# A change to a kernel

A Trainium2 kernel in raw Bass. Each change is traced through the code before it is run; then its result is given, and at the end why.

## The inputs

From the reference program:

~~~python
D_MODEL = 1024
BATCH = 1
SEQ = 1024
DEPTH = 2
DEC_BATCH = 8
DEC_SEQ = 16
PAST_LEN = 128
CHUNK = 64
Q_BLOCK = 128
N_MIXERS = 2
N_MLA = (DEPTH + 1) // 2
N_SB = DEPTH // 2
MLA_HEADS = 8
MLA_NOPE = 128
MLA_ROPE = 64
MLA_V = 128
MLA_Q_LORA = 512
MLA_KV_LORA = 256
MLA_IN = MLA_Q_LORA + MLA_KV_LORA + MLA_ROPE
ROPE_THETA = 10000.0
SB_HEADS = 16
SB_HEAD_DIM = 64
SB_WIDTH = SB_HEADS * SB_HEAD_DIM
D_FF = 4 * D_MODEL
EPS = 1e-6
kernel_name = 'hybrid_mla_stickbreaking_streaming_step'
_drawn_inputs = setup_inputs
def setup_inputs(seed: int = 0) -> dict:
    key = jax.random.key(seed)
    ks = jax.random.split(key, 24)
    f32 = jnp.float32
    def w(k, shape, fan_in):
        return jax.random.normal(k, shape, f32) * (fan_in ** -0.5)
    def gain(k, shape):
        return 1.0 + 0.1 * jax.random.normal(k, shape, f32)
    return {
        'x_prompt': jax.random.normal(ks[0], (BATCH, SEQ, D_MODEL), f32),
        'x_sample': jax.random.normal(ks[1], (DEC_BATCH, DEC_SEQ, D_MODEL), f32),
        'cache_mla_ckv': jax.random.normal(ks[2], (N_MLA, DEC_BATCH, PAST_LEN, MLA_KV_LORA), f32),
        'cache_mla_krope': jax.random.normal(ks[3], (N_MLA, DEC_BATCH, PAST_LEN, MLA_ROPE), f32),
        'cache_sb_k': jax.random.normal(ks[4], (N_SB, DEC_BATCH, PAST_LEN, SB_HEADS, SB_HEAD_DIM), f32),
        'cache_sb_v': jax.random.normal(ks[5], (N_SB, DEC_BATCH, PAST_LEN, SB_HEADS, SB_HEAD_DIM), f32),
        'norm_mix': gain(ks[6], (DEPTH, D_MODEL)),
        'norm_mlp': gain(ks[7], (DEPTH, D_MODEL)),
        'norm_final': gain(ks[8], (D_MODEL,)),
        'mla_w_in': w(ks[9], (N_MLA, D_MODEL, MLA_IN), D_MODEL),
        'mla_g_q': gain(ks[10], (N_MLA, MLA_Q_LORA)),
        'mla_w_qb': w(ks[11], (N_MLA, MLA_Q_LORA, MLA_HEADS * (MLA_NOPE + MLA_ROPE)), MLA_Q_LORA),
        'mla_g_kv': gain(ks[12], (N_MLA, MLA_KV_LORA)),
        'mla_w_kvb': w(ks[13], (N_MLA, MLA_KV_LORA, MLA_HEADS * (MLA_NOPE + MLA_V)), MLA_KV_LORA),
        'mla_w_o': w(ks[14], (N_MLA, MLA_HEADS * MLA_V, D_MODEL), MLA_HEADS * MLA_V),
        'sb_w_in': w(ks[15], (N_SB, D_MODEL, 3 * SB_WIDTH), D_MODEL),
        'sb_w_o': w(ks[16], (N_SB, SB_WIDTH, D_MODEL), SB_WIDTH),
        'mlp_w_up': w(ks[17], (DEPTH, D_MODEL, D_FF), D_MODEL),
        'mlp_w_down': w(ks[18], (DEPTH, D_FF, D_MODEL), D_FF),
    }
def setup_inputs(seed=0):
    import zlib
    import numpy as np
    out = dict(_drawn_inputs(seed))
    spreads = {}
    factors = {'mla_g_q': 3.319}
    for name, (base, spread) in spreads.items():
        noise = np.random.default_rng([zlib.crc32(name.encode()), seed]).standard_normal(out[name].shape)
        drawn = base * np.exp(spread * noise) if base else spread * noise
        out[name] = __import__('jax').numpy.asarray(drawn.astype(out[name].dtype))
    for name, factor in factors.items():
        out[name] = (out[name] * factor).astype(out[name].dtype)
    return out
~~~

## The kernel

This version passes the check below. Parts that the changes do not touch are left out, as marked.

~~~python
from contextlib import ExitStack
import numpy as np
import concourse.bass as bass
from concourse import mybir
F32 = mybir.dt.float32
F32R = mybir.dt.float32r
BF16 = mybir.dt.bfloat16
ACT = mybir.ActivationFunctionType
ALU = mybir.AluOpType
AX = mybir.AxisListType
P = 128
D_MODEL = 1024
# ... lines 13 to 16 left out
NT = NPT + 1
TOK = NT * P
HEADS, NOPE, ROPE, VDIM = 8, 128, 64, 128
# ... lines 20 to 22 left out
SB_HEADS, SB_DIM = 16, 64
# ... lines 24 to 47 left out
    def wait(self, engine, count):
        engine.wait_ge(self.sem, count + self.credit)
def mla_input_stage(nc, io, scratch):
    with nc.cleanup_on_exit(), ExitStack() as ctx:
        def sb(name, shape, dt=F32):
            return ctx.enter_context(nc.sbuf_tensor(name, shape, dt))
# ... lines 54 to 81 left out
        half = sb("a_half", [P, 1])
# ... lines 83 to 95 left out
        w_lo = [s["a_w_lo_pool"], s["a_w_lo_dve"]]
# ... lines 97 to 145 left out
            for t in range(NT + 2):
                if t + 2 < NT:
                    load_x(t + 2)
                if t < NT:
                    store(t)
                if t >= 2:
                    store_q(t - 2)
            for u in range(2):
                uses = (NT + 1 - u) // 2
                sp.wait_ge(s[f"a_st{u}"], 32 * uses)
                sp.wait_ge(s[f"a_stq{u}"], 16 * uses)
        @block.scalar
        def _(act):
            def squares(t):
                act.wait_ge(s[f"a_x{t % 2}"], 16 * (t // 2 + 1))
                if t >= 1:
                    act.wait_ge(s["a_sq"], t)
                act.activation(square_junk[:], x_in[t % 2][:], ACT.Square,
                               accum_out=sums[:, t, 0:1]).then_inc(s["a_sq"], 1)
            def h_hi(t):
                for b in range(2):
                    act.wait_ge(s["a_xt"], 2 * t + b + 1)
                    if t >= 2:
                        act.wait_ge(s["a_a2"], t - 1)
                    act.copy(h_t[t % 2][0][:, 4 * b:4 * b + 4, :], xt[:, b, :].rearrange(
                        "p (k c) -> p k c", k=4)).then_inc(s["a_h_hi"], 1)
            def latents_hi(t):
                act.wait_ge(s["a_cqt"], t + 1)
                act.copy(cqT[0][:, :, t * P:(t + 1) * P],
                         cqt.rearrange("p (k c) -> p k c", k=QT)).then_inc(s["a_cq_hi"], 1)
                act.wait_ge(s["a_ckt"], t + 1)
                act.copy(ckvT[0][:, :, t * P:(t + 1) * P],
                         ckt[:, 0:CT * P].rearrange("p (k c) -> p k c", k=CT)).then_inc(s["a_ck_hi"], 1)
                act.copy(krT[0][:, t * P:(t + 1) * P], ckt[:, CT * P:CT * P + P]).then_inc(s["a_ck_hi"], 1)
            def q_rope_hi(t, b):
                act.wait_ge(s["a_qrt"], 2 * t + b + 1)
                if t >= 2:
                    act.wait_ge(s[f"a_stq{t % 2}"], 16 * (t // 2))
                act.copy(qr_stack[t % 2][:, 4 * b:4 * b + 4, :], qrt.rearrange(
                    "p (k c) -> p k c", k=4)).then_inc(s["a_qrt_hi"], 1)
            def weights_hi(n):
                act.wait_ge(w_arrived[n], 16)
# ... lines 188 to 196 stand in the diff
            for t in range(NT + 2):
                if t + 1 < NT:
                    h_hi(t + 1)
                if t + 2 < NT:
                    squares(t + 2)
                if t < NT:
                    act.wait_ge(s["a_a1"], t + 1)
                    act.wait_ge(s["a_sq"], min(t + 3, NT))
                    if t >= 1:
                        act.wait_ge(s["a_kv_sq"], t)
                    act.activation(square_junk[:, 0:Q_LORA], a1, ACT.Square,
                                   accum_out=sums[:, t, 1:2]).then_inc(s["a_cq_sq"], 1)
                if t >= 2:
                    q_rope_hi(t - 2, 0)
                if 1 <= t <= NT:
                    latents_hi(t - 1)
                if t < NT:
                    act.wait_ge(s["a_a2"], t + 1)
                    act.wait_ge(s["a_cq_sq"], t + 1)
                    act.activation(square_junk[:, 0:KV_LORA], a2[:, 0:KV_LORA], ACT.Square,
                                   accum_out=sums[:, t, 2:3]).then_inc(s["a_kv_sq"], 1)
                if t >= 2:
                    q_rope_hi(t - 2, 1)
        @block.gpsimd
        def _(pool):
            pool.memset(half[:], -0.5).then_inc(s["a_half"], 1)
            pool.wait_ge(s["a_half"], 1)
            def inverse_rms(t, kind, n, squared, mean, done):
                pool.wait_ge(s[squared], t + 1)
                pool.tensor_scalar(means[:, t, kind:kind + 1], sums[:, t, kind:kind + 1], 1.0 / n, EPS,
                                   ALU.mult, ALU.add).then_inc(s[mean], 1)
                pool.wait_ge(s[mean], t + 1)
                pool.tensor_tensor(rs[:, t, kind:kind + 1], means[:, t, kind:kind + 1], half[:],
                                   ALU.pow).then_inc(s[done], 1)
            def weights_rest(n):
                pool.wait_ge(s["a_w_hi"], n + 1)
                raw, hi, lo = pieces[n]
                pool.tensor_tensor(lo, raw, f32(hi), ALU.subtract).then_inc(w_lo[0], 1)
            inverse_rms(0, 0, D_MODEL, "a_sq", "a_mean", "a_rs")
            weights_rest(0)
            weights_rest(2)
            inverse_rms(1, 0, D_MODEL, "a_sq", "a_mean", "a_rs")
# ... lines 239 to 246 left out
        def _(dve):
# ... lines 248 to 250 left out
                    dve.wait_ge(s["a_xt"], 2 * t)
                dve.scalar_tensor_tensor(out=xn[:], in0=x_in[t % 2][:], scalar=rs[:, t, 0:1],
                                         in1=gain_x[:], op0=ALU.mult, op1=ALU.mult).then_inc(s["a_xn"], 1)
            def h_lo(t):
                for b in range(2):
                    dve.wait_ge(s["a_h_hi"], 2 * t + b + 1)
                    dst = [h_t[t % 2][i][:, 4 * b:4 * b + 4, :] for i in range(2)]
                    dve.tensor_tensor(dst[1], xt[:, b, :].rearrange("p (k c) -> p k c", k=4),
                                      f32(dst[0]), ALU.subtract).then_inc(s["a_h_lo"], 1)
            def latents_lo(t):
                cols = slice(t * P, (t + 1) * P)
                dve.wait_ge(s["a_cq_hi"], t + 1)
                dve.tensor_tensor(cqT[1][:, :, cols], cqt.rearrange("p (k c) -> p k c", k=QT),
                                  f32(cqT[0][:, :, cols]), ALU.subtract).then_inc(s["a_cq_lo"], 1)
                dve.wait_ge(s["a_ck_hi"], 2 * (t + 1))
                dve.tensor_tensor(ckvT[1][:, :, cols], ckt[:, 0:CT * P].rearrange("p (k c) -> p k c", k=CT),
                                  f32(ckvT[0][:, :, cols]), ALU.subtract).then_inc(s["a_ck_lo"], 1)
                dve.tensor_tensor(krT[1][:, cols], ckt[:, CT * P:CT * P + P],
                                  f32(krT[0][:, cols]), ALU.subtract).then_inc(s["a_ck_lo"], 1)
            def rotate(out, parts, src, heads, t, mul_sem, done_sem, waits):
                for sem, v in waits:
                    dve.wait_ge(s[sem], v)
                table = [x[:, t:t + 1, :].rearrange("p o (i c) -> p o i c", i=2).broadcast_to(
                    [P, heads, 2, ROPE // 2]) for x in (cos_t[:], sin_t[:])]
                view = [x.rearrange("p (h i c) -> p h i c", h=heads, i=2) for x in (*parts, src)]
                dve.tensor_tensor(view[0], view[2], table[0], ALU.mult).then_inc(s[mul_sem], 1)
                dve.tensor_tensor(view[1], swap_halves(src, heads), table[1],
                                  ALU.mult).then_inc(s[mul_sem], 1)
                dve.wait_ge(s[mul_sem], 2 * (t + 1))
                twice = [x.rearrange("p (h o c) -> p h o c", h=heads, o=1).broadcast_to(
                    [P, heads, 2, ROPE]) for x in parts]
                dve.tensor_tensor(out.rearrange("p (h i c) -> p h i c", h=heads, i=2), *twice,
                                  ALU.add).then_inc(s[done_sem], 1)
            def q_rope_lo(t, b):
                dve.wait_ge(s["a_qrt_hi"], 2 * t + b + 1)
                low = qr_stack[t % 2][ROPE:P, 4 * b:4 * b + 4, :]
                dve.tensor_tensor(low, qrt[ROPE:P, :].rearrange("p (k c) -> p k c", k=4),
                                  f32(low), ALU.subtract).then_inc(s["a_qrt_lo"], 1)
            def weights_rest(n):
                dve.wait_ge(s["a_w_hi"], n + 1)
                raw, hi, lo = pieces[n]
                dve.tensor_tensor(lo, raw, f32(hi), ALU.subtract).then_inc(w_lo[1], 1)
# ... lines 293 to 300 stand in the diff
            dve.wait_ge(s["a_const"], 16 * N_CONST)
            for t in range(NT + 2):
                if t + 1 < NT:
                    h_lo(t + 1)
                if t + 2 < NT:
                    normalise_x(t + 2)
                if t < NT:
                    dve.wait_ge(s["a_cq_rs"], t + 1)
                    if t >= 1:
                        dve.wait_ge(s["a_cqt"], t)
                    dve.scalar_tensor_tensor(out=cq[:], in0=a1, scalar=rs[:, t, 1:2], in1=gain_q[:],
                                             op0=ALU.mult, op1=ALU.mult).then_inc(s["a_cq"], 1)
                if t >= 2:
                    q_rope_lo(t - 2, 0)
                if 1 <= t <= NT:
                    latents_lo(t - 1)
                if t < NT:
                    dve.wait_ge(s["a_kv_rs"], t + 1)
                    if t >= 2:
                        dve.wait_ge(s[f"a_st{t % 2}"], 32 * (t // 2))
                        dve.wait_ge(s["a_ckt"], t - 1)
                    dve.scalar_tensor_tensor(out=ckv[t % 2][:], in0=a2[:, 0:KV_LORA],
                                             scalar=rs[:, t, 2:3], in1=gain_kv[:],
                                             op0=ALU.mult, op1=ALU.mult).then_inc(s["a_ckv"], 1)
                    waits = [("a_kr", t)] if t >= 1 else []
                    rotate(kr[t % 2][:], (kr_cos[:], kr_sin[:]), a2[:, KV_LORA:KV_LORA + ROPE], 1, t,
                           "a_kr_mul", "a_kr", waits)
                if t >= 2:
                    q_rope_lo(t - 2, 1)
                if 1 <= t <= NT:
                    waits = [("a_qr", t)]
                    if t >= 2:
                        waits += [("a_qrot", t - 1), ("a_qrt", 2 * (t - 1))]
                    rotate(qr[:], (qr_cos[:], qr_sin[:]), qrp, HEADS, t - 1, "a_qr_mul", "a_qrot", waits)
        @block.tensor
        def _(pe):
            def transpose_x(t):
                pe.wait_ge(s["a_xn"], t + 1)
                for b in range(2):
                    if t >= 1:
                        pe.wait_ge(s["a_h_lo"], 2 * (t - 1) + b + 1)
                    for k in range(4):
# ... lines 343 to 373 left out
            def project(t, out, c0, c1, done, emptied):
# ... lines 375 to 377 left out
                for k in range(KT):
                    if t == 0:
                        pe.wait_ge(w_lo[k % 2], k // 2 + 1)
# ... lines 381 to 385 left out
            for t in range(NT + 2):
# ... lines 387 to 398 left out
                if t == 1:
                    for w in w_lo:
# ... lines 401 to 422 left out
def mla_attention_stage(nc, io, scratch):
    PAIRS = HEADS // 2
# ... lines 425 to 428 left out
    TAIL = {13: (0, 1), 14: (2, 3), 15: (4, 5, 6, 7), 16: (8, 9)}
    with nc.cleanup_on_exit(), ExitStack() as ctx:
        def sb(name, shape, dt=F32):
            return ctx.enter_context(nc.sbuf_tensor(name, shape, dt))
# ... lines 433 to 450 left out
        w_hi, w_lo = signal("b_w_hi"), signal("b_w_lo")
# ... lines 452 to 466 left out
        def pairs(engine, body):
            with engine.Fori(0, PAIRS - 1) as i:
                body(i, False)
            body(PAIRS - 1, True)
        block = ctx.enter_context(nc.Block())
        @block.sync
        def _(sp):
# ... lines 474 to 492 left out
            w_lo.wait(sp, 2)
            load_weights(1)
            def body(i, more_weights, more_pairs):
                for g in range(GROUPS - 1):
                    store(i, g)
                if more_weights:
                    w_lo.wait(sp, 2 * (i + 2))
# ... lines 500 to 504 left out
            with sp.Fori(0, PAIRS - 2) as i:
                body(i, True, True)
            body(PAIRS - 2, False, True)
            body(PAIRS - 1, False, False)
            for x in o_out:
                x.wait(sp, 16 * PAIRS * GROUPS // 2)
        @block.scalar
        def _(act):
# ... lines 513 to 529 left out
            def weights_hi(i):
                wq_in.wait(act, 32 * (i + 1))
                act.copy(wq[0][:], wq_raw[:]).then_inc(w_hi.sem, 1)
                wkv_in.wait(act, 16 * (i + 1))
                act.copy(wkv[0][:], wkv_raw[:]).then_inc(w_hi.sem, 1)
            def body(i, last):
# ... lines 536 to 562 left out
                for n in range(STEPS):
                    if n + 2 < STEPS:
                        exponential(n + 2)
                    if n == WEIGHTS_AT and not last:
                        weights_hi(i + 1)
# ... lines 568 to 570 left out
                    for m in TAIL.get(n, ()) if not last else ():
                        project_hi(i + 1, m)
                output(GROUPS - 1)
                for m in TAIL[STEPS] if not last else ():
                    project_hi(i + 1, m)
            weights_hi(0)
# ... lines 577 to 580 left out
        def _(dve):
# ... lines 582 to 603 left out
            def weights_lo(i):
                w_hi.wait(dve, 2 * i + 1)
                dve.tensor_tensor(wq[1][:], wq_raw[:], f32(wq[0][:]), ALU.subtract).then_inc(w_lo.sem, 1)
                w_hi.wait(dve, 2 * i + 2)
                dve.tensor_tensor(wkv[1][:], wkv_raw[:], f32(wkv[0][:]), ALU.subtract).then_inc(w_lo.sem, 1)
            def body(i, last):
# ... lines 610 to 641 left out
                for n in range(STEPS):
# ... lines 643 to 649 left out
                    for m in TAIL.get(n, ()) if not last else ():
                        project_lo(i + 1, m)
                for m in TAIL[STEPS] if not last else ():
# ... lines 653 to 658 left out
        def _(pe):
# ... lines 660 to 685 left out
            def body(i, is_last):
# ... lines 687 to 692 left out
                        out = score[n % 2][:, at:at + width]
                        keys = slice(key, key + width)
                        product(pe, out, [x[:, a, tile] for x in qn], [x[:, a, keys] for x in kn], True, False)
                        pe.matmul(out, qr[:, a, tile], krT[0][:, keys], start=False, stop=False)
                        last_chunk = (at, width, key) == chunks[-1]
                        last = pe.matmul(out, qr[:, a, tile], krT[1][:, keys], start=False, stop=not last_chunk)
                    end = first + used
                    last = pe.matmul(score[n % 2][:, end - P:end], io["ident16"][:], io["chunk_mask"][:],
                                     start=False, stop=True)
                    last.then_inc(s_done.sem, 1)
                def transposes(n):
                    normed.wait(pe, STEPS * i + n + 1)
                    for j, task in enumerate(transpose_tasks(n)):
                        m = tasks_before(n) + j
                        t_lo.wait(pe, T_TASKS * i + m - 2)
                        for c, (k, _) in enumerate(task):
                            last = pe.transpose(task_bank(m)[:, c * P:(c + 1) * P],
                                                prob[n % 3][:, k * P:(k + 1) * P], ident[:])
                        last.then_inc(t_done.sem, 1)
                def values(g):
                    a, last_q = g // 4, 2 * (g % 4) + 1
                    t_lo.wait(pe, T_TASKS * i + tasks_before(2 * g + 2))
                    o_done.wait(pe, GROUPS * i + g)
                    order = [(last_q, 0)] + [(k, k + 1) for k in range(last_q)]
                    for k, slot in order:
                        last = product(pe, bank[:, 7, 0:GQ],
                                       [x[:, k, a * VDIM:(a + 1) * VDIM] for x in v],
                                       [x[:, slot, :] for x in pt[g % 2]], k == last_q, k == last_q - 1)
                    last.then_inc(pv_done.sem, 1)
                proj_lo.wait(pe, PROJ * i + QK)
                qr_in.wait(pe, 16 * (i + 1))
                scores(0)
                scores(1)
                t_lo.wait(pe, T_TASKS * i)
                for n in range(QK, PROJ):
                    project(i, n)
                proj_lo.wait(pe, PROJ * (i + 1))
                zero_done.wait(pe, 4)
                scores(2)
                for n in range(STEPS):
                    if n + 3 < STEPS:
                        scores(n + 3)
# ... lines 735 to 742 stand in the diff
                for m in TAIL[STEPS] if not is_last else ():
                    project(i + 1, m)
            w_lo.wait(pe, 2)
            for n in range(QK):
                project(0, n, True)
            pairs(pe, body)
def mla_sample_stage(nc, io, scratch):
    assert (PAST + DEC_SEQ - 1) // CHUNK <= PAST // CHUNK
    with nc.cleanup_on_exit(), ExitStack() as ctx:
        def sb(name, shape, dt=F32):
            return ctx.enter_context(nc.sbuf_tensor(name, shape, dt))
        def signal(name, credit=0):
            return Signal(nc, name, credit)
        w_kvb = sb("c_wkvb", [P, CT, HEADS, NOPE + VDIM])
        wkT = sb("c_wkT", [P, HEADS, CT, P])
        cache_c = sb("c_cache_c", [P, DEC_BATCH, KV_LORA])
        cache_r = sb("c_cache_r", [P, DEC_BATCH, 2, ROPE])
        new_c = sb("c_new_c", [DEC_SEQ, DEC_BATCH, KV_LORA])
        qr_in = sb("c_qr_in", [P, HEADS, P])
        qr = sb("c_qr", [P, DEC_BATCH, HEADS, DEC_SEQ])
        qa = sb("c_qa", [P, CT, DEC_BATCH, HEADS, DEC_SEQ])
        keysT = [sb(f"c_keysT{u}", [P, CT + 1, KEYS]) for u in range(2)]
        prob = [sb(f"c_p{u}", [P, KEYS]) for u in range(2)]
        pT = [sb(f"c_pT{u}", [P, 2, P]) for u in range(2)]
        latent = sb("c_latent", [P, CT, HEADS, P])
        o_all = sb("c_o", [P, HEADS, P])
        stat = sb("c_stat", [P, DEC_BATCH, 4])
        bank = ctx.enter_context(nc.psum_tensor("c_ps", [P, 8, 512], F32))
        q_smp, ckvT, krT, ident = io["q_smp"], io["ckvT"], io["krT"], io["ident"]
        SMP = slice(SEQ, TOK)
        w_in, cache_in, qr_loaded, qr_ready = (signal(f"c_{n}") for n in ("w", "cache", "qrl", "qrr"))
        wt_done, wt_out, qa_done, qa_out = (signal(f"c_{n}") for n in ("wt", "wto", "qad", "qao"))
        kt_done, kt_past, kt_new = (signal(f"c_{n}") for n in ("kt", "ktp", "ktn"))
        s_done, nmax, nbias, exp_done = (signal(f"c_{n}") for n in ("s", "nm", "nb", "e"))
        recip, normed, t_done, t_out = (signal(f"c_{n}") for n in ("rc", "nd", "t", "to"))
        pv_done, lat_out, o_done, o_out, stored = (signal(f"c_{n}") for n in ("pv", "lo", "o", "oo", "st"))
        block = ctx.enter_context(nc.Block())
        @block.sync
        def _(sp):
            sp.dma_start(w_kvb[:].rearrange("p k h c -> p k (h c)"),
                         io["mla_w_kvb"][0].rearrange("(k p) n -> p k n", p=P)).then_inc(w_in.sem, 16)
            sp.dma_start(qr_in[:], scratch["qr"][:, :, SMP].rearrange("h p c -> p h c")).then_inc(
# ... lines 785 to 835 left out
        def _(dve):
# ... lines 837 to 839 left out
            def new_keys(b):
# ... lines 841 to 843 left out
                dve.tensor_tensor(keysT[b % 2][:, 0:CT, PAST:KEYS], f32(ckvT[0][:, :, cols]),
                                  f32(ckvT[1][:, :, cols]), ALU.add).then_inc(kt_new.sem, 1)
                dve.tensor_tensor(keysT[b % 2][:, CT, PAST:KEYS], f32(krT[0][:, cols]),
                                  f32(krT[1][:, cols]), ALU.add).then_inc(kt_new.sem, 1)
# ... lines 848 to 929 left out
class NormToFeatures:
    def __init__(self, nc, ctx, name, x, gain, xn, junk, h_t, bank, ident):
# ... lines 932 to 934 left out
        self.half = ctx.enter_context(nc.sbuf_tensor(f"{name}_half", [P, 1], F32))
        self.squared, self.mean, self.rs, self.normed, self.turned, self.hi, self.lo, self.half_set = (
            Signal(nc, f"{name}_{n}") for n in ("sq", "mean", "rs", "xn", "xt", "hi", "lo", "half"))
# ... lines 938 to 942 left out
    def pool_start(self, pool):
        pool.memset(self.half[:], -0.5).then_inc(self.half_set.sem, 1)
        self.half_set.wait(pool, 1)
    def pool_inverse_rms(self, pool, t):
        self.squared.wait(pool, t + 1)
        pool.tensor_scalar(self.stat[:, t, 1:2], self.stat[:, t, 0:1], 1.0 / D_MODEL, EPS,
                           ALU.mult, ALU.add).then_inc(self.mean.sem, 1)
        self.mean.wait(pool, t + 1)
        pool.tensor_tensor(self.stat[:, t, 2:3], self.stat[:, t, 1:2], self.half[:],
                           ALU.pow).then_inc(self.rs.sem, 1)
    def dve_scale(self, dve, t, stored=None):
        self.rs.wait(dve, t + 1)
        if t >= 2 and stored:
            stored[t % 2].wait(dve, 16 * (t // 2))
        elif t >= 2:
            self.turned.wait(dve, 2 * (t - 1))
        dve.scalar_tensor_tensor(out=self.xn[t % 2][:], in0=self.x[:, t, :], scalar=self.stat[:, t, 2:3],
                                 in1=self.gain[:], op0=ALU.mult, op1=ALU.mult).then_inc(self.normed.sem, 1)
    def pe_transposes(self, pe, t):
        self.normed.wait(pe, t + 1)
        for b in range(2):
            if t >= 2:
                self.lo.wait(pe, 2 * (t - 2) + b + 1)
            for c in range(4):
                k = 4 * b + c
                last = pe.transpose(self.bank[:, 2 * (t % 2) + b, c * P:(c + 1) * P],
                                    self.xn[t % 2][:, k * P:(k + 1) * P], self.ident[:])
            last.then_inc(self.turned.sem, 1)
    def _bank(self, t, b):
        return self.bank[:, 2 * (t % 2) + b, :].rearrange("p (k c) -> p k c", k=4)
    def act_hi(self, act, t):
        for b in range(2):
            self.turned.wait(act, 2 * t + b + 1)
            act.copy(self.h_t[0][:, 4 * b:4 * b + 4, t * P:(t + 1) * P], self._bank(t, b)).then_inc(
                self.hi.sem, 1)
    def dve_lo(self, dve, t):
        for b in range(2):
            self.hi.wait(dve, 2 * t + b + 1)
            hi, lo = (h[:, 4 * b:4 * b + 4, t * P:(t + 1) * P] for h in self.h_t)
            dve.tensor_tensor(lo, self._bank(t, b), f32(hi), ALU.subtract).then_inc(self.lo.sem, 1)
def tokens_split(nc, ctx, name):
    hi = ctx.enter_context(nc.sbuf_tensor(f"{name}_h", [P, KT, TOK], F32R))
    with nc.sbuf_tensor(f"{name}_raw", [P, KT, TOK], F32) as raw:
        pass
    return raw, (hi, ctx.enter_context(nc.sbuf_tensor(f"{name}_l", [P, KT, TOK], F32R)))
def output_and_mlp_stage(nc, io, scratch, layer, w_o, load_x, tokens, next_gain):
# ... lines 989 to 992 left out
    HALVES = 2
    DOWN = NT * HALVES
    O_PIECES = ((0, 1), (1, 3), (3, 6), (6, 9))
    x = io["x"]
    with nc.cleanup_on_exit(), ExitStack() as ctx:
        name = f"m{layer}"
        def sb(n, shape, dt=F32, stack=ctx):
            return stack.enter_context(nc.sbuf_tensor(f"{name}_{n}", shape, dt))
# ... lines 1001 to 1027 left out
        norm = NormToFeatures(nc, ctx, f"{name}n", x, gain, xn, junk, h_t, bank, io["ident"])
# ... lines 1029 to 1032 left out
        w_hi, w_lo = signal("whi"), [signal("wlo_pool"), signal("wlo_dve")]
# ... lines 1034 to 1038 left out
        added = signal("add", 3)
# ... lines 1040 to 1057 left out
            if load_x:
                sp.dma_start(x[:, 0:NPT, :], io["x_prompt"][0].rearrange("(t p) d -> p t d", p=P)).then_inc(
                    x_in.sem, 16)
                sp.dma_start(x[:, NPT, :], io["x_sample"].rearrange("b s d -> (b s) d")).then_inc(x_in.sem, 16)
            sp.dma_start(gain[:], io["norm_mlp"][layer:layer + 1, :].broadcast_to([P, D_MODEL])).then_inc(
                gain_in.sem, 16)
            for g in range(2, len(O_PIECES)):
                load_outputs(g)
            up_rows = io["mlp_w_up"][layer].rearrange("(k p) f -> p k f", p=P)
            down_rows = io["mlp_w_down"][layer].rearrange("(f p) d -> f p d", p=P)
            def body(c, last):
                for j in range(CH):
                    up_lo.wait(sp, CH * c + j)
                    sp.dma_start(up_raw[:], up_rows[:, :, bass.ds((CH * c + j) * P, P)]).then_inc(up_in.sem, 16)
                    dn_lo.wait(sp, CH * c + j)
                    sp.dma_start(dn_raw[:], down_rows[CH * c + j]).then_inc(dn_in.sem, 16)
                if not last:
                    return
                up_done.wait(sp, 12 * c + 9)
                sp.dma_start(gain_2[:], next_gain.broadcast_to([P, D_MODEL])).then_inc(gain_in.sem, 16)
                if final:
                    for t in range(NT):
                        norm_2.normed.wait(sp, t + 1)
                        rows = io["y_prompt"][0, t * P:(t + 1) * P, :] if t < NPT else \
                            io["y_sample"].rearrange("b s d -> (b s) d")
                        sp.dma_start(rows, xn[t % 2][:]).then_inc(y_out[t % 2].sem, 16)
                    for u in range(2):
                        y_out[u].wait(sp, 16 * ((NT + 1 - u) // 2))
            chunks(sp, body)
        @block.scalar
        def _(act):
            relu_done.start(act)
            def output_hi(t):
                g = [a <= t < b for a, b in O_PIECES].index(True)
                cols = slice(t * P, (t + 1) * P)
                o_in[g].wait(act, 16)
                act.copy(h_t[0][:, :, cols], o_raw[:, :, cols]).then_inc(o_hi.sem, 1)
            for k in range(KT):
                w_in[k].wait(act, 16)
                act.copy(w_o_t[k][1][0][:], w_o_t[k][0][:]).then_inc(w_hi.sem, 1)
                if k == 0:
                    output_hi(0)
# ... lines 1100 to 1110 stand in the diff
                    up_in.wait(act, 16 * (CH * c + j + 1))
                    up_done.wait(act, 3 * (CH * c + j) - 3)
                    act.copy(w_up[j % 2][0][:], up_raw[:]).then_inc(up_hi.sem, 1)
                up_split(0)
                up_split(1)
                for j in range(CH):
                    dn_in.wait(act, 16 * (CH * c + j + 1))
                    dn_done.wait(act, DOWN + DOWN * c)
                    act.copy(w_dn[j][0][:], dn_raw[:]).then_inc(dn_hi.sem, 1)
                    for g in range(3):
                        n = 3 * j + g
                        up_done.wait(act, 12 * c + n + 1)
                        sq_done.wait(act, 12 * c + n - 1)
                        act.activation(relu[n % 2][:], bank[:, (n + 2) % 4, 0:GROUP], ACT.Relu).then_inc(
                            relu_done.sem, 1)
                        relu_done.wait(act, 12 * c + n + 1)
                        act.activation(u_t[0][:, j, g * GROUP:(g + 1) * GROUP], relu[n % 2][:],
                                       ACT.Square).then_inc(u_hi.sem, 1)
                    if j + 2 < CH:
                        up_split(j + 2)
                if not last:
                    return
                for t in range(NT + 1):
                    if t < NT:
                        added.wait(act, DOWN + DOWN * c + HALVES * (t + 1))
                        norm_2.act_squares(act, t)
                    if t >= 1 and not final:
                        norm_2.act_hi(act, t - 1)
            chunks(act, body)
        @block.gpsimd
        def _(pool):
            up_lo.start(pool)
            dn_lo.start(pool)
            norm.pool_start(pool)
            norm_2.pool_start(pool)
            for k in range(0, KT, 2):
                w_hi.wait(pool, k + 1)
                raw, (hi, lo) = w_o_t[k]
                pool.tensor_tensor(lo[:], raw[:], f32(hi[:]), ALU.subtract).then_inc(w_lo[0].sem, 1)
            for t in range(NT):
                norm.pool_inverse_rms(pool, t)
            def body(c, last):
                def up_rest(j):
                    up_hi.wait(pool, CH * c + j + 1)
                    pool.tensor_tensor(w_up[j % 2][1][:], up_raw[:], f32(w_up[j % 2][0][:]),
                                       ALU.subtract).then_inc(up_lo.sem, 1)
                up_rest(0)
                up_rest(1)
                for j in range(CH):
                    dn_hi.wait(pool, CH * c + j + 1)
                    pool.tensor_tensor(w_dn[j][1][:], dn_raw[:], f32(w_dn[j][0][:]), ALU.subtract).then_inc(
                        dn_lo.sem, 1)
                    if j + 2 < CH:
                        up_rest(j + 2)
                if last:
                    for t in range(NT):
                        norm_2.pool_inverse_rms(pool, t)
            chunks(pool, body)
        @block.vector
        def _(dve):
            added.start(dve)
            u_lo.start(dve)
            sq_done.start(dve)
            def add(t, half, count):
                n = HALVES * t + half
                dn_done.wait(dve, count + n + 1)
                cols = slice(half * 512, (half + 1) * 512)
                dve.tensor_tensor(x[:, t, cols], bank[:, 4 + n % 3, :], x[:, t, cols], ALU.add).then_inc(
                    added.sem, 1)
            def output_lo(t):
                o_hi.wait(dve, t + 1)
                hi, lo = (h[:, :, t * P:(t + 1) * P] for h in h_t)
                dve.tensor_tensor(lo, o_raw[:, :, t * P:(t + 1) * P], f32(hi), ALU.subtract).then_inc(o_lo.sem, 1)
            output_lo(0)
            for k in range(1, KT, 2):
                w_hi.wait(dve, k + 1)
                raw, (hi, lo) = w_o_t[k]
                dve.tensor_tensor(lo[:], raw[:], f32(hi[:]), ALU.subtract).then_inc(w_lo[1].sem, 1)
            output_lo(1)
            output_lo(2)
# ... lines 1191 to 1206 stand in the diff
                    cols = slice(g * GROUP, (g + 1) * GROUP)
                    relu_done.wait(dve, 12 * c + n + 1)
                    u_lo.wait(dve, 12 * c + n - 1)
                    dve.tensor_tensor(sq[n % 2][:], relu[n % 2][:], relu[n % 2][:], ALU.mult).then_inc(
                        sq_done.sem, 1)
                    u_hi.wait(dve, 12 * c + n + 1)
                    sq_done.wait(dve, 12 * c + n + 1)
                    dve.tensor_tensor(u_t[1][:, j, cols], sq[n % 2][:], f32(u_t[0][:, j, cols]),
                                      ALU.subtract).then_inc(u_lo.sem, 1)
                if last:
                    gain_in.wait(dve, 32)
                for t in range(NT + 2 if last else NT):
                    if t < NT:
                        for half in range(HALVES):
                            add(t, half, DOWN + DOWN * c)
                    if last and 1 <= t <= NT:
                        norm_2.dve_scale(dve, t - 1, y_out if final else None)
                    if last and t >= 2 and not final:
                        norm_2.dve_lo(dve, t - 2)
            chunks(dve, body)
        @block.tensor
        def _(pe):
            up_done.start(pe)
            dn_done.start(pe)
            def down(t, half, w, weights, count, ready=None):
                n = HALVES * t + half
                added.wait(pe, count + n - 2)
                for j, d in enumerate(weights):
                    if ready:
                        ready(j)
                    last = product(pe, bank[:, 4 + n % 3, :], [u[:, j, t * P:(t + 1) * P] for u in w],
                                   [m[:, half * 512:(half + 1) * 512] for m in d], j == 0,
                                   j == len(weights) - 1)
                last.then_inc(dn_done.sem, 1)
            for t in range(NT):
                o_lo.wait(pe, t + 1)
# ... lines 1243 to 1251 stand in the diff
                    j, g = n // 3, n % 3
                    relu_done.wait(pe, 12 * c + n - 3)
                    up_lo.wait(pe, CH * c + j + 1)
                    if j == 0:
                        norm.lo.wait(pe, 2 * (NT if g == 2 else NT - 1))
                    for k in range(KT):
                        done = product(pe, bank[:, (n + 2) % 4, 0:GROUP], [w[:, k, :] for w in w_up[j % 2]],
                                       [h[:, k, g * GROUP:(g + 1) * GROUP] for h in h_t], k == 0, k == KT - 1)
                    done.then_inc(up_done.sem, 1)
                dn_lo.wait(pe, CH * (c + 1))
                for t in range(NT):
                    u_lo.wait(pe, 12 * c + 9 + t // 3 + 1)
                    for half in range(HALVES):
                        down(t, half, u_t, w_dn, DOWN + DOWN * c)
                    if last and not final and t >= 2:
                        if t == 2:
                            relu_done.wait(pe, 12 * (c + 1))
                        norm_2.pe_transposes(pe, t - 2)
                if last and not final:
                    norm_2.pe_transposes(pe, NT - 2)
                    norm_2.pe_transposes(pe, NT - 1)
            chunks(pe, body)
def sb_input_stage(nc, io, scratch, h_t):
    WIDTH = 512
    GROUPS_W = 3 * D_MODEL // WIDTH
    PIECES = 4
    with nc.cleanup_on_exit(), ExitStack() as ctx:
        def sb(name, shape, dt=F32):
            return ctx.enter_context(nc.sbuf_tensor(name, shape, dt))
        def signal(name, credit=0):
            return Signal(nc, name, credit)
        w = []
        for u in range(2 * PIECES):
            hi = sb(f"d_w{u}h", [P, 2, WIDTH], F32R)
            with nc.sbuf_tensor(f"d_w{u}raw", [P, 2, WIDTH], F32) as raw:
                pass
            w.append((raw, hi, sb(f"d_w{u}l", [P, 2, WIDTH], F32R)))
        stage = [sb(f"d_out{u}", [P, WIDTH]) for u in range(3)]
        bank = ctx.enter_context(nc.psum_tensor("d_ps", [P, 8, 512], F32))
        w_in = [signal(f"d_w_in{u}") for u in range(2 * PIECES)]
        w_hi, w_lo = signal("d_w_hi"), [signal("d_wlo_dve"), signal("d_wlo_pool")]
        done, copied, stored = signal("d_done"), signal("d_copied"), [signal(f"d_st{u}") for u in range(3)]
# ... lines 1294 to 1324 left out
        def _(act):
            def weights_hi(n):
                w_in[n % (2 * PIECES)].wait(act, 16 * (n // (2 * PIECES) + 1))
                raw, hi, _ = w[n % (2 * PIECES)]
                act.copy(hi[:], raw[:]).then_inc(w_hi.sem, 1)
            for n in range(PIECES):
                weights_hi(n)
            for n in range(TASKS):
                g, t = n // NT, n % NT
                if t >= NT - PIECES and g + 1 < GROUPS_W:
                    weights_hi((g + 1) * PIECES + t - (NT - PIECES))
# ... lines 1336 to 1339 left out
        def weights_rest(engine, n):
            w_hi.wait(engine, n + 1)
            raw, hi, lo = w[n % (2 * PIECES)]
            engine.tensor_tensor(lo[:], raw[:], f32(hi[:]), ALU.subtract).then_inc(w_lo[n % 2].sem, 1)
# ... lines 1344 to 1352 left out
        def _(pe):
            for n in range(TASKS):
# ... lines 1355 to 1357 left out
                for k in range(KT):
                    if t == 0 and k % 2 == 0:
                        piece = g * PIECES + k // 2
                        w_lo[piece % 2].wait(pe, piece // 2 + 1)
# ... lines 1362 to 1365 left out
class SbSchedule:
    PAIRS = SB_HEADS // 2
    PAIR_STEPS = 2 * NPT
    STEPS = 2 * PAIR_STEPS
    PREPARE_TASKS = [(kind, a, 4 * half, 4) for kind in range(2) for a in range(2) for half in range(2)]
# ... lines 1371 to 1392 left out
    def before(cls, n, last=False):
        return sum(len(cls.tasks(m, last)) for m in range(n))
def sb_attention_stage(nc, io, scratch):
    S = SbSchedule
    BODIES = S.PAIRS // 2
    TASKS = S.before(S.STEPS)
    with nc.cleanup_on_exit(), ExitStack() as ctx:
        def sb(name, shape, dt=F32):
            return ctx.enter_context(nc.sbuf_tensor(name, shape, dt))
# ... lines 1402 to 1566 left out
        def _(dve):
# ... lines 1568 to 1577 left out
            def scan(i, n):
# ... lines 1579 to 1581 left out
                dve.tensor_tensor_scan(rest[n % 2][:, SEQ - used:SEQ][:, ::-1], keep[n % 2][:, 0:used][:, ::-1],
                                       zero[:].broadcast_to([P, used]), 1.0, ALU.mult, ALU.add).then_inc(
# ... lines 1584 to 1693 left out
def sb_sample_stage(nc, io, scratch):
    PAIRS = SB_HEADS // 2
    HALF = PAIRS // 2
    STEPS = 2 * DEC_BATCH
    ROWS = 2 * DEC_SEQ
    with nc.cleanup_on_exit(), ExitStack() as ctx:
        def sb(name, shape, dt=F32):
            return ctx.enter_context(nc.sbuf_tensor(name, shape, dt))
        def signal(name, credit=0):
            return Signal(nc, name, credit)
        q_tok = sb("f_q_tok", [P, PAIRS, P])
        k_tok = sb("f_k_tok", [P, PAIRS, P])
        cache_k = sb("f_ck", [P, DEC_BATCH, PAIRS, P])
        cache_v = sb("f_cv", [P, DEC_BATCH, PAIRS, P])
        new_v = sb("f_nv", [DEC_SEQ, DEC_BATCH, PAIRS, P])
        q_z = sb("f_qz", [P, DEC_BATCH, PAIRS, P])
        new_kT = sb("f_nkT", [P, PAIRS, P])
        keysT = [sb(f"f_kT{u}", [P, PAIRS, KEYS]) for u in range(2)]
# ... lines 1712 to 1715 left out
        o_all = sb("f_o", [P, PAIRS, P])
# ... lines 1717 to 1788 left out
        def _(dve):
# ... lines 1790 to 1804 left out
            def output(n):
                b, half = n // 2, n % 2
                pv_done.wait(dve, n + 1)
                for a in range(2):
                    rows = slice(a * SB_DIM, (a + 1) * SB_DIM)
                    dve.tensor_copy(
                        o_all[rows, half * HALF:(half + 1) * HALF, b * DEC_SEQ:(b + 1) * DEC_SEQ],
# ... lines 1812 to 1814 left out
            for n in range(STEPS):
# ... lines 1816 to 1821 left out
                dve.tensor_tensor_scan(rest[n % 2][:, 0:KEYS][:, ::-1], keep[n % 2][:][:, ::-1],
                                       zero[:].broadcast_to([P, KEYS]), 1.0, ALU.mult, ALU.add).then_inc(
# ... lines 1824 to 1832 left out
        def _(pe):
# ... lines 1834 to 1852 left out
            def scores(n):
                b, half = n // 2, n % 2
                kt_past.wait(pe, 2 * b + half + 1)
# ... lines 1856 to 1859 left out
                for c in range(HALF):
                    pair = half * HALF + c
# ... lines 1862 to 1871 left out
            def values(n):
                b, half = n // 2, n % 2
# ... lines 1874 to 1876 left out
                for c in range(HALF):
                    pair, cols = half * HALF + c, slice(c * ROWS, (c + 1) * ROWS)
# ... lines 1879 to 1897 left out
def build(nc, io):
    with ExitStack() as ctx:
        def sb(name, shape, dt=F32):
            return ctx.enter_context(nc.sbuf_tensor(name, shape, dt))
# ... lines 1902 to 1937 left out
def shape_constants():
    half = ROPE // 2
# ... lines 1940 to 1944 left out
    def by_tile(a, b):
        both = np.concatenate([a, b], axis=1).reshape(NT, P, 2 * half)
# ... lines 1947 to 1971 left out
~~~

## The check

Each version is built for the chip and then run in the instruction-level simulator with its race detector on. The run must end, and the outputs must be finite and agree with the reference within bounds. A version can fail by a data race, a semaphore race, a deadlock, NaN or inf, wrong values, a read of memory that it has not written, or a refusal by the build. The simulator fills memory that was never written with NaN and refuses most reads of bytes that still belong to an earlier tile.

## Change 1, to the kernel above

~~~diff
--- before.py
+++ after.py
@@ -188,9 +188,11 @@
                 raw, hi, _ = pieces[n]
                 act.copy(hi, raw).then_inc(s["a_w_hi"], 1)
             squares(0)
-            for n in range(4):
+            for n in range(2):
                 weights_hi(n)
             h_hi(0)
+            for n in range(2, 4):
+                weights_hi(n)
             squares(1)
             for n in range(4, NW):
                 weights_hi(n)
@@ -293,8 +295,8 @@
             dve.wait_ge(s["a_gain"], 16)
             normalise_x(0)
             weights_rest(1)
+            h_lo(0)
             weights_rest(3)
-            h_lo(0)
             normalise_x(1)
             for n in range(5, NW, 2):
                 weights_rest(n)
@@ -735,8 +737,8 @@
                     transposes(n)
                     if n % 2 == 0 and n >= 2:
                         values(n // 2 - 1)
-                    if n == min(TAIL):
-                        w_lo.wait(pe, 2 * (i + 2) if not is_last else 2 * PAIRS)
+                    if n == min(TAIL) and not is_last:
+                        w_lo.wait(pe, 2 * (i + 2))
                     for m in TAIL.get(n, ()) if not is_last else ():
                         project(i + 1, m)
                 values(GROUPS - 1)
@@ -1100,11 +1102,11 @@
             for t in range(1, NT):
                 output_hi(t)
             for t in range(NT + 1):
+                if t >= 1:
+                    norm.act_hi(act, t - 1)
                 if t < NT:
                     added.wait(act, HALVES * (t + 1))
                     norm.act_squares(act, t)
-                if t >= 1:
-                    norm.act_hi(act, t - 1)
             norm.turned.wait(act, 2 * NT)
             def body(c, last):
                 def up_split(j):
@@ -1191,16 +1193,15 @@
             if load_x:
                 x_in.wait(dve, 32)
             gain_in.wait(dve, 16)
-            for t in range(NT + 2):
-                if t < NT:
-                    for half in range(HALVES):
-                        add(t, half, 0)
+            for t in range(NT):
+                for half in range(HALVES):
+                    add(t, half, 0)
+                    if half == 0 and t >= 1:
+                        norm.dve_lo(dve, t - 1)
+                norm.dve_scale(dve, t)
                 if t + 3 < NT:
                     output_lo(t + 3)
-                if 1 <= t <= NT:
-                    norm.dve_scale(dve, t - 1)
-                if t >= 2:
-                    norm.dve_lo(dve, t - 2)
+            norm.dve_lo(dve, NT - 1)
             def body(c, last):
                 for n in range(12):
                     j, g = n // 3, n % 3
@@ -1243,9 +1244,8 @@
                 for half in range(HALVES):
                     down(t, half, h_t, [w for _, w in w_o_t], 0,
                          (lambda k: w_lo[k % 2].wait(pe, k // 2 + 1)) if t == half == 0 else None)
-                if t >= 2:
-                    norm.pe_transposes(pe, t - 2)
-            norm.pe_transposes(pe, NT - 2)
+                    if half == 0 and t >= 1:
+                        norm.pe_transposes(pe, t - 1)
             norm.pe_transposes(pe, NT - 1)
             def body(c, last):
                 for n in range(12):
~~~

### Trace

**Step 1, the hunks.**
(a) `mla_input_stage`, scalar: `h_hi(0)` moves between `weights_hi(1)` and `weights_hi(2)`. It touches `xt`, `h_t[0][0]`, `a_h_hi`, `a_w_hi`.
(b) Same stage, vector: `h_lo(0)` moves before `weights_rest(3)`. It touches `h_t[0][1]`, `a_h_lo`, `w_lo[1]`.
(c) `mla_attention_stage`, tensor: the last pair drops `w_lo.wait(pe, 2 * PAIRS)`.
(d) `output_and_mlp_stage`, scalar: `act_hi(t-1)` now precedes `act_squares(t)`.
(e) Same stage, vector: `dve_lo(t-1)` sits between the two adds of tile t, `dve_scale(t)` follows them, `output_lo(t+3)` comes after, and `dve_lo(NT-1)` closes. It touches `x`, `xn`, `h_t[1]` and banks 0 to 6.
(f) Same stage, tensor: `pe_transposes(t-1)` sits between `down(t,0)` and `down(t,1)`, and one transpose remains after the loop.

**Step 2, hunks (a) and (b): can the start cycle?**
The scalar queue runs squares(0), w0, w1, h_hi(0), w2, w3, squares(1). `h_hi(0)` waits `a_xt` 1 and 2, which need `transpose_x(0)` and so `a_xn` 1. `normalise_x(0)` is first on the vector queue and needs the pool's `inverse_rms(0)`, which needs only `a_sq` 1. Nothing in that chain needs w2 or w3.
The pool then does `weights_rest(0)` (`a_w_hi` 1) and `weights_rest(2)` (`a_w_hi` 3). The latter now comes after h_hi(0), which is reached. `inverse_rms(1)` needs `a_sq` 2 from squares(1), behind w3.
The vector queue runs rest(1) (`a_w_hi` 2), h_lo(0) (`a_h_hi` 1, 2), rest(3) (`a_w_hi` 4), normalise_x(1). Every wait points at something earlier in this order.
The tensor lines 387 to 398 are left out. A projection of tile 0 consumes `h_t[0]`, so transpose 0 has to come first there.

**Step 3, hunks (a) and (b): data.**
Do counts still name the same work? `a_w_hi` rises as pieces 0, 1, 2, 3 in order. `a_h_hi` still has h_hi(0) first. `w_lo[1]` counts piece 1 then piece 3, and `a_h_lo` counts its two halves. In `h_lo` the vector read of `xt[:, b]` follows the scalar read of the same half through `a_h_hi`, so the two engines do not meet in that half. The moved instructions write different tensors from the weight pieces. No wait in view used their former adjacency, since PE waits both `w_lo` semaphores explicitly.

**Step 4, hunk (c): is a needed wait lost?**
PAIRS is 4. Pair i=2 is not last, and waits `w_lo` for 2*(2+2)=8 at n=13. The last pair waited for 2*4=8 at the same place, already met on the same queue, and it projects nothing for a next pair (`if not is_last`). The wait was a repeat, so neither weights nor semaphore cleanup lose an edge.

**Step 5, hunks (d) to (f): run the first tiles.**
NT is 9, since TOK is NT*128 over 1024 prompt and 128 sample tokens. `added` has credit 3, so `added.wait(pe, n-2)` means n-2 real adds.
Tile 0: PE down n=0, n=1 (banks 4, 5). DVE adds both. Scalar squares(0) waits `added` 2. Pool gives `rs` 1. DVE `dve_scale(0)` writes `xn[0]`, `normed` 1, then `output_lo(3)`, whose `output_hi(3)` precedes the scalar loop.
Tile 1: PE down n=2 (bank 6, 0 adds needed), then transposes(0) on `normed` 1 into banks 0 and 1, `turned` 2. DVE add n=2, then `dve_lo(0)` waits `hi` 1, 2. Scalar t=1 does `act_hi(0)` first, on `turned` 1, 2. PE down n=3 into bank 4 needs one real add. DVE add n=3, and scalar squares(1) waits four adds. That lets `dve_scale(1)` write `xn[1]`.
With the old scalar order, squares(1) would precede act_hi(0) and block on add n=3, which stands behind dve_lo(0). The new order in (d) avoids exactly this.

**Step 6, a middle tile, t=4.**
PE: `o_lo` 5 comes from `output_lo(4)` in DVE trip 1. down n=8 needs 6 adds, done in trip 2. transposes(3) needs `normed` 4 (trip 3) and `lo` 2*(3-2)+b+1 = 3, 4, from dve_lo(1) in trip 2. Then down n=9 needs 7 adds, that is add n=6 of trip 3.
DVE: add n=8 on `dn_done`, dve_lo(3) on `hi` 7, 8, add n=9, then `dve_scale(4)` on `rs` 5 and `turned` 6. `turned` 6 means tiles 0 to 2 are transposed, so `xn[0]` is free.
Scalar: act_hi(3) waits `turned` 7, 8, then squares(4) waits 10 adds. All reached.

**Step 7, does the feature write hit outputs still being multiplied?**
`act_hi(3)` overwrites `h_t[0]` columns of tile 3, which both `down(3, ...)` calls read. Those precede transposes(3) on PE, and the Trainium skill's TensorE page states matmuls complete in program order, so `turned` covers them.
`h_t[1]` shares bytes with `o_raw` by `tokens_split`. `dve_lo(3)` writes only tile 3's columns. `output_hi(3)` and `output_lo(3)` read them before `down(3)` through `o_hi` and `o_lo`. `output_lo(7)`, issued later, touches other columns. Is anything of tile 4's second half harmed by the inserted transpose? No, it reads columns of tile 4.

**Step 8, banks.**
Transposes use banks 0 to 3, downs 4 to 6. transposes(4) writes banks 0 and 1, while dve_lo(3) reads 2 and 3. A return to banks 2 and 3 at tile 5 waits `lo` 7, 8. Bank 4+n%3 is reused after n-3's add. The inserted transpose falls after the stop of down(t,0), so no accumulation group is open, and it targets other banks. The PSUM page's bank-by-quadrant rule for engines is kept by these waits.

**Step 9, vector read after its own write.**
`dve_scale(t)` now comes right after `add(t,1)` on `x[:, t, :]`. The vector page says same-engine queue order does not make a read after write safe. Its `rs` wait depends on pool, which depends on `squared`, from a square that waited `added` 2*(t+1). The second add's completion is thus covered.

**Step 10, the last tile and handover.**
Trip 8: down n=16, transposes(7), down n=17, then transposes(8) after the loop on `normed` 9. DVE finishes dve_scale(8), then dve_lo(8). Scalar t=9 does act_hi(8). Tiles 0 to 8 are each turned once: `turned` 18, `lo` 18.
The first body writes bank 2 (n=0) after `lo` 16, which covers tile 7 in banks 2 and 3. n=2 uses bank 0 and waits `lo` 18, covering tile 8. Columns for g=0, 1 are tiles 0 to 5. `norm.turned.wait(act, 18)` still follows every down, so weight memory taken over afterwards stays guarded.
The layout of `xn` and `junk` (lines 1001 to 1027) is left out, as is the body of `act_squares`. `xn[0]` is now written one trip earlier, with only that unseen layout open.

**Step 11, weighing.**
No fault was found. The riskiest new access is `dve_lo(t-1)` between the two adds with `act_hi(t-1)` overwriting attention outputs. `self.turned.wait(act, 2 * t + b + 1)`, with the transposes placed after both downs of that tile, closes it. The forecast is a pass, with remaining doubt on the unseen allocation lines.

Verdict before the run: it passes the check (chance of passing: 92 in 100).

### Result

The version passed the check.

## Why change 1 passed

A near version deadlocked:

~~~text
DeadlockException: Deadlock detected!
simulate(): machine quiescent with 61 timeline(s) still parked — deadlock:
  core 0 I-17479: parked on SemWait { wait: SyncWait { sync_type: semaphore, id: 139, ant_name: Some("m0_uplo"), wait_mode: sem_ge_reg, wait_value: None, wait_reg: Some("SP_tmp_4892") }, receive_overhead_ns: 0 }
  core 0 I-4994: parked on SemWait { wait: SyncWait { sync_type: semaphore, id: 149, ant_name: Some("m0_add"), wait_mode: sem_ge_imm, wait_value: Some(7), wait_reg: None }, receive_overhead_ns: 4 }
[cut]
~~~

From that version to this one:

~~~diff
--- before.py
+++ after.py
@@ -1103,9 +1103,9 @@
                 output_hi(t)
             for t in range(NT + 1):
+                if t >= 1:
+                    norm.act_hi(act, t - 1)
                 if t < NT:
                     added.wait(act, HALVES * (t + 1))
                     norm.act_squares(act, t)
-                if t >= 1:
-                    norm.act_hi(act, t - 1)
             norm.turned.wait(act, 2 * NT)
             def body(c, last):
~~~

The easiest break is a wait cycle between ScalarE and VectorE in `output_and_mlp_stage`. In each trip from t=1 the vector queue now runs `add(t, 0)`, `norm.dve_lo(dve, t - 1)`, `add(t, 1)`. `dve_lo(0)` waits `self.hi` 1 and 2, raised only by `act_hi(0)`. With the squares first, the scalar queue would sit at `added.wait(act, HALVES * (t + 1))` for t=1. That wait needs four real adds, and the fourth is `add(1, 1)`, behind `dve_lo(0)`.

The near version's message fits. `added` is `signal("add", 3)`, so the wait value is 4 + 3 = 7, and I-4994 is parked on `m0_add` with `wait_value: Some(7)`. The message names no engine for it. Among the printed waits on that semaphore, PE's `count + n - 2` also reaches 7 at n=6, but PE cannot get there: transposes(1) stands before it and waits `normed` 2, which `dve_scale(1)` raises only after `add(1, 1)`. That leaves the scalar wait, and the one-hunk difference agrees. The `m0_uplo` wait is probably downstream.

The line that keeps this version right is `norm.act_hi(act, t - 1)` placed before the `added` wait. It needs only `turned` 2t, from the transposes issued after `down(t, 0)`, and so nothing from `add(t, 1)`. The deciding rule comes from the code: each engine's queue blocks at a wait, so no wait may need work placed behind it.

The trace in hindsight. Step 5 decided it: it ran tiles 0 and 1, and stated that squares(1) ahead of act_hi(0) would block on add n=3, behind dve_lo(0). The near version's run agrees, since four real adds plus credit 3 give the printed 7. Recounted: `down` n=8 needs 6 adds, n=9 needs 7, transposes(3) needs `lo` 3 and 4, and the last `turned` and `lo` are 18. Steps 2 and 10 left open the tensor lines 387 to 398, the layout of `xn` and `junk`, and `act_squares`; in the simulator the pass settles these for this version. It says nothing about a chip, where this version was not run.

To carry over. When a wait is moved between two increments on one queue, run the engine that supplies it and check that it does not first wait for the second increment. Count any credit when matching a printed wait value to a trip.
